# A change to a kernel

A Trainium2 kernel in raw Bass. Each change is traced through the code before it is run; then its result is given, and at the end why.

## The inputs

From the reference program:

~~~python
D_MODEL = 1024
BATCH = 1
SEQ = 512
DEPTH = 2
CHUNK = 64
Q_BLOCK = 128
A_WIDTH = D_MODEL // 2
CONV_WIDTH = 31
B_WIDTH = D_MODEL // 2
LRU_BLOCKS = 8
LRU_BLOCK_DIM = B_WIDTH // LRU_BLOCKS
LRU_CONV_WIDTH = 4
LRU_C = 8.0
IN_WIDTH = 2 * A_WIDTH + 2 * B_WIDTH
DIFF_HEADS = D_MODEL // 128
DIFF_HEAD_DIM = 64
DIFF_V_DIM = 2 * DIFF_HEAD_DIM
QK_WIDTH = DIFF_HEADS * 2 * DIFF_HEAD_DIM
V_WIDTH = DIFF_HEADS * DIFF_V_DIM
ROPE_THETA = 10000.0
D_FF = ((8 * D_MODEL // 3 + 255) // 256) * 256
LN_EPS = 1e-5
DN_ALPHA = (2 * DEPTH) ** 0.25
DN_BETA = (8 * DEPTH) ** -0.25
N_EVEN = (DEPTH + 1) // 2
N_ODD = DEPTH // 2
NEG_INF = -1e30
HEAD_DIM = 64
H_SB = 4
H_FOX = 4
H_MLA = 4
H_DIL = 4
N_HEADS_OUT = H_SB + H_FOX + H_MLA + H_DIL
D_MIX = N_HEADS_OUT * HEAD_DIM
MLA_Q_LORA = 256
MLA_KV_LORA = 128
MLA_NOPE = 64
MLA_ROPE = 32
MLA_V = HEAD_DIM
DIL_BRANCHES = ((128, 1), (512, 4), (2048, 16))
N_BR = len(DIL_BRANCHES)
N_SB = 3 * H_SB * HEAD_DIM
N_GROUPS = 4
TOP_K = 2
def setup_inputs(seed=0):
    out = dict(first_inputs(seed))
    for name, value in second_inputs(seed + 1).items():
        if name != "x":
            out[name + "_2"] = value
    return out
def setup_inputs(seed=0):
    import zlib
    import numpy as np
    out = dict(_drawn_inputs(seed))
    spreads = {}
    factors = {'even_b_in': 3.58,
     'even_conv_b': 4.077,
     'even_cnorm_g': 5.371,
     'even_cnorm_b': 6.999,
     'even_lru_conv_b': 3.647,
     'even_b_a': 42.303,
     'even_b_x': 33.098,
     'odd_subln_g': 5.683,
     'b_forget_2': 8.0,
     'g_cq_2': 8.0,
     'g_ckv_2': 5.064,
     'g_head_2': 3.994,
     'b_group_2': 23.966,
     'b_expert_2': 8.0}
    for name, (base, spread) in spreads.items():
        noise = np.random.default_rng([zlib.crc32(name.encode()), seed]).standard_normal(out[name].shape)
        drawn = base * np.exp(spread * noise) if base else spread * noise
        out[name] = __import__('jax').numpy.asarray(drawn.astype(out[name].dtype))
    for name, factor in factors.items():
        out[name] = (out[name] * factor).astype(out[name].dtype)
    return out
~~~

## The kernel

This version passes the check below. Parts that the changes do not touch are left out, as marked.

~~~python
from contextlib import ExitStack, contextmanager
from dataclasses import dataclass, field
import numpy as np
import concourse.bass as bass
from concourse import mybir
F32 = mybir.dt.float32
F32R = mybir.dt.float32r
U32 = mybir.dt.uint32
I32 = mybir.dt.int32
ALU = mybir.AluOpType
ACT = mybir.ActivationFunctionType
AX = mybir.AxisListType
P = 128
T = 512
D = 1024
DT = D // P
QB = T // P
# ... lines 18 to 35 left out
KEPT = [0, 1, 2, 3, 5]
# ... lines 37 to 45 left out
LAYERS2 = 2
# ... lines 47 to 108 left out
    at, out = 0, {}
# ... lines 110 to 115 left out
class Counts:
    def __init__(self, eng):
        self.eng, self.n, self.turns = eng, {}, []
    def of(self, event, scale=1, more=0):
        total = self.n.get(event, 0) * scale + more
        for reg, per in self.turns:
            if per.get(event):
                total = reg * (per[event] * scale) + total
        return total
    def add(self, event, k=1):
# ... lines 126 to 128 left out
        before = dict(self.n)
# ... lines 130 to 188 left out
def granule_banks(kind, g):
    rows = [[(3, 0)], [(2, 0), (0, 384)], [(1, 0)]][g]
    table = {"diff": M_CHUNK, "sb": M_STRICT}.get(kind, M_TRI)
# ... lines 192 to 208 left out
def buffer_of(kind, who):
    if kind == "diff":
        return who % 2
    return 0 if kind == "dil" else ({"mla": 0, "fox": 2, "sb": 4}[kind] + who) % 2
def stage_of(kinds, jobs, ropes, scores, before):
    s = Stage(jobs, ropes)
    if before:
# ... lines 216 to 218 left out
        s.m0 = before.m0 + sum(u.kind in ("diff", "sb") for u in before.units)
        s.r0 = before.r0 + len(before.ropes)
        s.x0 = before.x0 + len(before.aux)
    for kind, whos in kinds:
        for who in whos:
# ... lines 224 to 226 left out
            else:
                s.units += [Unit(kind, who, granule_banks(kind, g)) for g in range(3)]
                for sub in range(1 if kind == "diff" else 2):
                    row = who if kind == "diff" else {"sb": 0, "fox": 4, "mla": 8}[kind] + 2 * who + sub
                    v = who if kind == "diff" else {"sb": V_SB, "fox": V_FOX, "mla": V_MLA}[kind] + 2 * who + sub
# ... lines 232 to 235 left out
        for bank in unit.banks:
# ... lines 237 to 244 left out
    at = (0, 0)
    for h, head in enumerate(s.heads):
        at = max((scores[head.last] + 1, 1), (value_step(s, head) + 1, 1), (at[0] + at[1], 1 - at[1]))
# ... lines 248 to 268 left out
def value_step(s, head):
# ... lines 270 to 273 left out
    first = {"dil": V_DIL + 8 + head.who - head.who % 2, "fox": V_FOX + 2 * head.who, "sb": V_SB + 2 * head.who}[head.kind]
    return next(t for t, (what, i) in enumerate(s.jobs) if what == "v" and i[0] == first)
def build(nc, a, out):
    es = ExitStack()
    xs_d = nc.dram_tensor("xs_d", (QB, P, D), F32).ap()
    ys_d = nc.dram_tensor("ys_d", (BLOCKS + 1, BLOCK, D), F32).ap()
    kept_d = nc.dram_tensor("kept_d", (QB, P, D), F32).ap()
    xs_all, ys_all = (t.rearrange("b p d -> (b p) d") for t in (xs_d, ys_d))
    with es:
        def sb(name, *shape, dt=F32):
            return es.enter_context(nc.sbuf_tensor("sb_" + name, list(shape), dt))
        def sem(name):
            return es.enter_context(nc.semaphore(name))
        x_tok = sb("x_tok", P, QB, D)
        tabs = sb("tabs", P, 4, T)
        masks = sb("masks", P, M_COLS, dt=F32R)
# ... lines 290 to 296 stand in the diff
        experts = sb("experts", P, 2, 2 * PAIRS + WHOLE, dt=I32)
        source = sb("source", P, BLOCKS, dt=U32)
        front = 8 * SLOT
        arena = es.enter_context(nc.sbuf_tensor(
            "arena", [P, front + 2560 + 1280 + 512 + 1024 + (BIG + 12 + DT) * T + 2 * D], F32))
        base = nc.sbuf_base - 4 * arena.shape[1]
        def at(name, offset, *shape, dt=F32):
            return nc.alloc_sbuf_tensor_at("at_" + name, list(shape), dt, offset=base + 4 * offset)
        ring = at("ring", 0, P, RING, SLOT)
# ... lines 306 to 314 left out
        xh = (at("xh_hi", xh_at, P, DT, T, dt=F32R), at("xh_lo", xh_at + DT * T, P, DT, T, dt=F32R),
# ... lines 316 to 325 left out
        spare_out = at("spare_out", qk_at, P, 2, LAST, D, dt=F32R)
        qk = at("qk", qk_at, P, 16, T)
        oh = xh
        x_flat = x_tok[:, :, :].rearrange("p a t -> p (a t)")
# ... lines 330 to 341 left out
        inv = route[:, :, 0:16]
# ... lines 343 to 347 left out
        after = at("after", gate_at, P, 2, T + 1)
# ... lines 349 to 354 left out
        gb = at("gb", o_at + DT * T, P, 2, D)
        spare_mix = at("spare_mix", big_at, P, 2, LAST, D, dt=F32R)
        spare_ffn = at("spare_ffn", shared_at + 2 * T, P, 2, LAST, D, dt=F32R)
# ... lines 358 to 367 left out
        e_lo = at("e_lo", split_at + SPLIT * CHUNK, P, SPLIT, CHUNK, dt=F32R)
        back = at("back", split_at + 4 * D, P, QB, 2, D)
        x_at = split_at + 2 * SPLIT * CHUNK
        xs = at("xs", x_at, P, D)
        xs_hi = at("xs_hi", x_at + D, P, DT, BLOCK, dt=F32R)
        xs_lo = at("xs_lo", x_at + 2 * D, P, DT, BLOCK, dt=F32R)
        xs_full = at("xs_full", x_at + D, P, DT, BLOCK)
        eh = at("eh", x_at + 3 * D, P, T)
        eh_full = at("eh_full", x_at + 3 * D + T, P, ET, BLOCK)
# ... lines 377 to 382 stand in the diff
        hot_slot = at("hot_slot", x_at, P, 2 * QB, BLOCK, dt=F32R)
        hot_block = at("hot_block", x_at + D, P, 2 * QB, 2 * BLOCKS, dt=F32R)
        divided = at("divided", x_at + D + 256, P, 4, 2 * QB)
        hot_flat = at("hot_flat", x_at + D + 512, P, 2 * QB, BLOCKS)
        reached = at("reached", x_at + D + 768, P, 2 * QB, BLOCKS + 1)
        places = at("places", rest_at, P, QB + 1, 64)
        tally = at("tally", rest_at + 544, P, 512)
        picks = at("picks", rest_at + 512, P, QB, 8, dt=U32)
        sq = shared
# ... lines 392 to 401 left out
        diag3 = x_tok[:, :, :].rearrange("p a t -> p (a t)").rearrange("p (k t) -> p k t", t=P)
# ... lines 403 to 409 left out
        ps = es.enter_context(nc.psum_tensor("ps", [P, 8, T], F32))
# ... lines 411 to 415 left out
        act_hi = sem("act_hi")
        act_split = sem("act_split")
# ... lines 418 to 492 left out
        hot_done = sem("hot_done")
        source_full = sem("source_full")
        xt_full = sem("xt_full")
        xt_out = sem("xt_out")
        tok_kept = sem("tok_kept")
        x_scaled = sem("x_scaled")
        experts_in = sem("experts_in")
        late_in = sem("late_in")
# ... lines 501 to 506 stand in the diff
        raw_full = [sem(f"raw_full{b}") for b in range(DEEP)]
        rounded = sem("rounded")
        halved = sem("halved")
        used = sem("used")
        fed = sem("fed")
        xs_in = sem("xs_in")
        turned = sem("turned")
        xs_rounded = sem("xs_rounded")
# ... lines 515 to 522 left out
        back_in = [sem(f"back_in{q}") for q in range(QB)]
        var_in = sem("var_in")
        root_in = sem("root_in")
        z_done = sem("z_done")
        z_turned = sem("z_turned")
        out_done = sem("out_done")
        def settle(e):
            e.sem_inc(settled, 1)
        def load_tiles(e, c, groups, srcs, width):
            with c.loop(groups, {"group": 1}) as i:
                for b in range(RING):
                    e.wait_ge(slot_split[b], c.of("group", 1, 1))
# ... lines 535 to 537 left out
        def split_act(e, c, width, b, ahead):
            e.wait_ge(w_full[b], c.of("group", 16, 16 + 16 * ahead))
            e.activation(w_hi[:, b % 2, 0:width], ring[:, b, 0:width], ACT.Copy).then_inc(hi_done[b], 1)
        def split_dve(e, c, width, b, ahead):
            e.wait_ge(hi_done[b], c.of("group", 1, 1 + ahead))
            e.tensor_tensor(w_lo[:, b % 2, 0:width], ring[:, b, 0:width], w_hi[:, b % 2, 0:width].bitcast(F32),
                            ALU.subtract).then_inc(slot_split[b], 1)
        def take_tiles(e, c, groups, split, width, take, start=True, end=True, loop=True):
            def group(i, last):
                for b in range(RING):
                    e.wait_ge(tile_done[b], c.of("group", 1, 2))
# ... lines 549 to 566 left out
        def hidden_tiles(e, c, split, take, down, between=None):
            def group(i, last, between=None):
                for b in range(RING):
                    e.wait_ge(tile_done[b], c.of("group", 1, 2))
# ... lines 571 to 575 left out
                    else:
                        down(e, c.of("group", 1, 1), DOWN, spare_ffn, b - 2)
# ... lines 578 to 589 left out
        def mul_tiles(e, c, groups, halves):
            def tile(b):
                e.wait_ge(slot_split[b], c.of("group", 1, 2))
                e.wait_ge(bank_free[b], c.of("group", 1, 1))
# ... lines 594 to 596 left out
            e.wait_ge(act_split, c.of("halves"))
# ... lines 598 to 607 left out
        def mul_part(e, b, bank, halves, part):
            cols = slice(2 * P * part, 2 * P * (part + 1))
            for k in range(DT):
                m = mul3(e, ps[:, bank, cols], k, P, b, halves[0][:, k, cols], halves[1][:, k, cols],
                         part == 0 and k == 0, part == 1 and k == DT - 1)
            return m
        def first_part(e, c, t, halves, split):
            if t == 0:
                e.wait_ge(act_split, c.of("halves", 1, 4))
# ... lines 617 to 619 left out
        def halve_act(e, c, halves, src):
            for j in range(DT):
                e.activation(halves[0][:, j, :], src(j), ACT.Copy).then_inc(act_hi, 1)
        def halve_dve(e, c, halves, src):
            for j in range(DT):
                e.wait_ge(act_hi, c.of("halves", 1, j + 1))
                e.tensor_tensor(halves[1][:, j, :], src(j), halves[0][:, j, :].bitcast(F32), ALU.subtract)\
                    .then_inc(act_split, 1)
            c.add("halves", DT)
        def halve_pe(e, c):
            e.wait_ge(act_split, c.of("halves", 1, DT))
            settle(e)
            c.add("halves", DT)
        def silu_act(e, c, b, j):
            e.wait_ge(hid_done, c.of("hidden", 1, 1))
            c.add("hidden")
            return e.activation(h_raw[:, j % 2, :], ps[:, b, :], ACT.Silu)
        def hidden_dve(e, c, b, j, hi, lo, gate=None):
            e.wait_ge(bank_free[b - 1], c.of("group", 1, 2))
# ... lines 639 to 647 left out
            e.tensor_tensor(lo, h, hi.bitcast(F32), ALU.subtract).then_inc(hid_done, 1)
# ... lines 649 to 655 left out
        def mix_split_act(e, base, t):
            e.wait_ge(w_full[t % RING], 16 * (base + t // RING + 1))
            e.activation(mix_slot(t)[0], ring[:, t % RING, :], ACT.Copy).then_inc(hi_done[t % RING], 1)
        def mix_split_dve(e, base, t):
            hi, lo = mix_slot(t)
            e.wait_ge(hi_done[t % RING], base + t // RING + 1)
            e.tensor_tensor(lo, ring[:, t % RING, :], hi.bitcast(F32), ALU.subtract).then_inc(slot_split[t % RING], 1)
        def tile_split_act(e, t):
            e.wait_ge(w_full[t % RING], 16 * (t // RING + 1))
            e.activation(w_hi[:, t % 2, :], ring[:, t % RING, :], ACT.Copy).then_inc(hi_done[t % RING], 1)
        def tile_split_dve(e, t):
            e.wait_ge(hi_done[t % RING], t // RING + 1)
            e.tensor_tensor(w_lo[:, t % 2, :], ring[:, t % RING, :], w_hi[:, t % 2, :].bitcast(F32), ALU.subtract)\
                .then_inc(slot_split[t % RING], 1)
        def mixer_pe(e, c, after, ahead):
# ... lines 671 to 685 left out
            def part(t, q, sides):
# ... lines 687 to 694 left out
            for t in range(16):
# ... lines 696 to 698 left out
                for k in range(DT):
                    if t == 0 and k % 2 == 0:
                        e.wait_ge(act_split, k + 2)
# ... lines 702 to 720 left out
            for t in range(4):
                e.wait_ge(slot_split[t], base + 2)
                e.wait_ge(act_split, halves + (2 if t < 2 else 4))
# ... lines 724 to 738 left out
            for t in range(4):
                part(t, QB - 1, (1,)).then_inc(tile_done[t], 1)
            for q in range(QB):
                for t in range(4, 8):
                    if q == 0:
                        e.wait_ge(slot_split[t % RING], base + 3)
                        e.wait_ge(act_split, halves + t + 1)
# ... lines 746 to 756 left out
        def mixer_act(e, c, col):
# ... lines 758 to 772 left out
            def x_half(k):
                e.activation(low[0][:, k:k + 2, :], low[2][:, k:k + 2, :], ACT.Copy).then_inc(act_hi, 2)
# ... lines 775 to 785 left out
            for t in range(16):
# ... lines 787 to 793 left out
                if t == 1:
# ... lines 795 to 798 left out
                    e.activation(small[:, 16:20], small[:, 12:16], ACT.Ln, bias=1.0).then_inc(lam_in, 1)
# ... lines 800 to 824 left out
            for k in (4, 6):
                e.activation(low[0][:, k:k + 2, :], root_a[:, k - 4:k - 2, :], ACT.Copy).then_inc(act_hi, 2)
# ... lines 827 to 829 left out
            e.activation(conv[:, 3, :], ps[:, 7, :], ACT.Identity, bias=col("conv_b", 3)).then_inc(conv3_in, 1)
# ... lines 831 to 839 left out
            for j in range(AT):
# ... lines 841 to 843 left out
                e.activation(low[0][:, j, :], conv[:, j, :], ACT.Copy).then_inc(act_hi, 1)
# ... lines 845 to 848 left out
        def mixer_dve(e, c, col):
# ... lines 850 to 877 left out
            def x_half(k):
                e.wait_ge(act_hi, k + 2)
                e.tensor_tensor(low[1][:, k:k + 2, :], low[2][:, k:k + 2, :], low[0][:, k:k + 2, :].bitcast(F32),
                                ALU.subtract).then_inc(act_split, 2)
# ... lines 882 to 946 left out
            for k in (4, 6):
                e.wait_ge(act_hi, DT + k - 2)
                e.tensor_tensor(low[1][:, k:k + 2, :], root_a[:, k - 4:k - 2, :], low[0][:, k:k + 2, :].bitcast(F32),
                                ALU.subtract).then_inc(act_split, 2)
# ... lines 951 to 957 left out
            e.sem_inc(conv2_free, 1)
# ... lines 959 to 973 left out
            for j in range(AT):
                e.wait_ge(act_hi, DT + 4 + j + 1)
                e.tensor_tensor(low[1][:, j, :], conv[:, j, :], low[0][:, j, :].bitcast(F32), ALU.subtract)\
                    .then_inc(act_split, 1)
            c.add("halves", DT)
            for b in range(RING):
                e.sem_inc(bank_free[b], 2)
            c.add("group", 2)
        def row_split_act(e, base, slots, spare, t):
# ... lines 983 to 985 left out
            e.activation(dst, ring[:, b, 0:cols], ACT.Copy).then_inc(hi_done[b], 1)
        def row_split_dve(e, base, slots, spare, t):
# ... lines 988 to 991 left out
            e.tensor_tensor(lo, ring[:, b, 0:cols], hi.bitcast(F32), ALU.subtract).then_inc(slot_split[b], 1)
# ... lines 993 to 1002 left out
        def rows_dve(e, c, slots, spare):
# ... lines 1004 to 1006 left out
            for b in range(RING):
                e.sem_inc(bank_free[b], n // RING)
# ... lines 1009 to 1047 left out
        def quarter(q):
            return slice(q * P, (q + 1) * P)
        def norm_params(n):
            if n < 4:
                name = "mf"[n % 2]
                return [p1[:, COL1[f"{name}{v}{n // 2}"]:COL1[f"{name}{v}{n // 2}"] + DT] for v in "gb"]
            l, which = (n - 4) // 2, 1 + n % 2
            return [p2[:, l * NP2 + COL2[f"ln{which}_{v}"]:l * NP2 + COL2[f"ln{which}_{v}"] + DT] for v in "gb"]
        def sum_dve(e, c, n, prods, q):
            if q < QB - 1:
                e.wait_ge(prod_full, (QB - 1) * prods + q + 1)
            else:
                e.wait_ge(tile_done[RING - 1], c.of("group", 1, 1))
# ... lines 1061 to 1069 left out
        def stats_dve(e, q):
            for s in range(2):
                e.bn_stats(moments[:, q, 6 * s:6 * s + 6], x_tok[:, q, T * s:T * s + T])
            e.drain()
            e.bn_aggr(moments[:, q, 12:14], moments[:, q, 0:12]).then_inc(var_in, 1)
        def root_act(e, n, q):
            e.wait_ge(var_in, QB * n + q + 1)
            e.activation(moments[:, q, 15:16], moments[:, q, 13:14], ACT.Sqrt, bias=consts[:, C_EPS1:C_EPS1 + 1])\
                .then_inc(root_in, 1)
        def scale_dve(e, n, q):
            e.wait_ge(root_in, QB * n + q + 1)
            e.reciprocal(moments[:, q, 14:15], moments[:, q, 15:16])
            e.drain()
            e.tensor_scalar(x_tok[:, q, :], x_tok[:, q, :], moments[:, q, 12:13], moments[:, q, 14:15],
                            ALU.subtract, ALU.mult).then_inc(z_done, 1)
        def turn_pe(e, n, q):
            e.wait_ge(z_done, QB * n + q + 1)
            for half in range(2):
                for j in range(4):
                    m = e.transpose(ps[:, 2 * q + half, quarter(j)], x_tok[:, q, quarter(4 * half + j)], ident)
                m.then_inc(z_turned, 1)
        def feature_act(e, n, q, dst):
            gain, shift = norm_params(n)
            e.wait_ge(z_turned, 2 * (QB * n + q) + 1)
            for j in range(4):
                m = e.activation(dst[:, j, quarter(q)], ps[:, 2 * q, quarter(j)], ACT.Identity,
                                 bias=shift[:, j:j + 1], scale=gain[:, j:j + 1])
            return m
        def feature_dve(e, n, q, dst):
            gain, shift = norm_params(n)
            e.wait_ge(z_turned, 2 * (QB * n + q) + 2)
# ... lines 1101 to 1104 left out
        def halves_act(e, c, n, q, halves):
            full = halves[2]
            feature_act(e, n, q, full)
            e.drain()
            for half in range(2):
                part = slice(4 * half, 4 * half + 4)
                if half:
                    e.wait_ge(turned_dve, QB * n + q + 1)
                e.activation(halves[0][:, part, quarter(q)], full[:, part, quarter(q)], ACT.Copy).then_inc(act_hi, 1)
        def halves_dve(e, c, n, q, halves):
            full = halves[2]
            feature_dve(e, n, q, full).then_inc(turned_dve, 1)
            e.drain()
            for half in range(2):
                part = slice(4 * half, 4 * half + 4)
                e.wait_ge(act_hi, c.of("halves", 1, 2 * q + half + 1))
                e.tensor_tensor(halves[1][:, part, quarter(q)], full[:, part, quarter(q)],
                                halves[0][:, part, quarter(q)].bitcast(F32), ALU.subtract).then_inc(act_split, 1)
# ... lines 1123 to 1133 left out
        def norm_dve(e, c, n, prods, halves):
# ... lines 1135 to 1139 left out
            for q in range(QB):
# ... lines 1141 to 1144 left out
                else:
                    feature_dve(e, n, q, x_feat).then_inc(turned_dve, 1)
            if halves is not None:
                c.add("halves", DT)
        def residual_dve(e, n, piece):
            if piece == 0:
                e.wait_ge(gb_in, 16 * (KEPT.index(n) + 1))
                e.wait_ge(z_turned, 2 * QB * (n + 1))
# ... lines 1153 to 1158 left out
        def norm_pool(e, n):
            e.wait_ge(x_ready, QB * (KEPT.index(n) + 1))
            settle(e)
            e.dma_start(gb[:, :, :].rearrange("p a t -> p (a t)"), a["lnb"][KEPT.index(n) + 1]).then_inc(gb_in, 16)
# ... lines 1163 to 1247 left out
        def job_split_act(e, s, t):
# ... lines 1249 to 1252 left out
            e.activation(w_hi[:, b, :], ring[:, b, :], ACT.Copy).then_inc(job_high[b], 1)
# ... lines 1254 to 1266 left out
        def attend_pe(e, c, s, after, ahead):
# ... lines 1268 to 1273 left out
            def project(t):
                b = t % 2
                if t < 2:
                    if t == 0:
                        e.wait_ge(act_split, halves + DT)
                        settle(e)
                    mul_part(e, b, job_bank(t), xh, 1).then_inc(job_done[b], 1)
# ... lines 1281 to 1327 left out
            def inputs_of(v):
# ... lines 1329 to 1334 left out
                if unit.kind == "sb" and v % 3 == len(units) % 3:
                    e.wait_ge(evicted, s.j0 + 1 + s.jobs.index(("sb", 2 + unit.who)))
# ... lines 1337 to 1383 left out
            def turn(u):
                unit = units[u]
                if unit.kind in ("diff", "sb"):
                    e.wait_ge(mixed, s.m0 + sum(w.kind in ("diff", "sb") for w in units[:u + 1]))
# ... lines 1388 to 1444 left out
            def turn_late(p):
# ... lines 1446 to 1449 left out
                else:
                    e.wait_ge(act_split, halves + DT + p - 1)
                e.wait_ge(o_scaled, DT * s.n + p + 1)
                turn_head(p, late_bank(p))
            def ready(k):
                e.wait_ge(act_split, halves + DT + k + 1)
# ... lines 1456 to 1486 left out
            def first(base):
# ... lines 1488 to 1499 left out
                e.wait_ge(act_split, halves + 2 * DT)
# ... lines 1501 to 1539 left out
        def head_high(e, s, p, gain):
            dst, src_ = head_tile(s, p, 0)
            if p < EARLY:
                e.wait_ge(aux_free, s.aux["head", p] + 1)
                e.activation(dst, src_, ACT.Copy).then_inc(act_hi, 1)
            else:
                late_full(e, s, p)
                e.activation(dst, ps[:, late_bank(p), :], ACT.Copy, scale=gain(tile_of(s, p))).then_inc(act_hi, 1)
        def head_low(e, c, s, p, gain):
            dst, src_ = head_tile(s, p, 1)
            high = head_tile(s, p, 0)[0].bitcast(F32)
            e.wait_ge(act_hi, c.of("halves", 1, p + 1))
            if p < EARLY:
                e.tensor_tensor(dst, src_, high, ALU.subtract).then_inc(act_split, 1)
            else:
                late_full(e, s, p)
                e.scalar_tensor_tensor(dst, ps[:, late_bank(p), :], gain(tile_of(s, p)), high, ALU.mult, ALU.subtract)\
                    .then_inc(act_split, 1)
# ... lines 1558 to 1582 left out
        def head_roots(e, s, h0, h1, bias=0.0):
            return e.activation(inv[:, :, h0:h1], inv[:, :, h0:h1], ACT.Sqrt, bias=bias, scale=per_tile(s) / P)
        def attend_act(e, c, s, gain):
            units, heads, first_block = s.units, s.heads, is_first(s)
            early = per_tile(s) * EARLY
            def exps(v):
# ... lines 1589 to 1601 left out
                for bank in unit.banks:
                    for c0, c1 in bank.rows:
                        at_ = r
                        if unit.kind == "diff":
                            m = e.activation(prob[:, bank.slot, :][:, c0:c1], ps[:, bank.slot, c0:c1], ACT.Exp,
                                             bias=stat[:, v % 4, at_:at_ + 1], accum_out=stat[:, v % 4, 8 + r:9 + r])
                        else:
                            m = e.activation(prob[:, bank.slot, :][:, c0:c1], ps[:, bank.slot, c0:c1], ACT.Exp,
                                             bias=stat[:, v % 4, at_:at_ + 1])
                        r += 1
                m.then_inc(exped, 1)
            def evict(t):
                dst, scale = job_dst(s, t)
# ... lines 1615 to 1623 left out
                e.activation(dst, src_, ACT.Copy, scale=scale).then_inc(evicted, 1)
# ... lines 1625 to 1634 left out
            def forget_gates():
# ... lines 1636 to 1644 left out
                e.activation(g, g, ACT.Ln, bias=1.0).then_inc(kept_gate, 1)
            def latents(step):
# ... lines 1647 to 1649 left out
                if step == 4:
                    e.wait_ge(aux_full, s.aux["sum", 0] + 1)
                    e.activation(inv[:, 0, 0:2 * QB], ps[:, AUX_BANK, 0:2 * QB], ACT.Sqrt,
                                 bias=consts[:, C_EPS2:C_EPS2 + 1]).then_inc(aux_free, 1)
# ... lines 1654 to 1696 left out
        def attend_dve(e, c, s, gain):
# ... lines 1698 to 1766 left out
            def latents(step):
# ... lines 1768 to 1772 left out
                if step in (6, 7):
# ... lines 1774 to 1780 left out
                    if n:
                        e.drain()
                        e.sem_inc(lat_out, 1)
                if step == 9:
# ... lines 1785 to 1794 left out
                    e.sem_inc(gates_done, 1)
# ... lines 1796 to 1837 left out
        def swap_sp(e, s, n):
# ... lines 1839 to 1847 left out
            half = 32 if rows.start == 0 else 16
            for at_ in range(rows.start, rows.stop, half):
                other = at_ + half if (at_ - rows.start) // half % 2 == 0 else at_ - half
                e.dma_start(rope_buffer(s, n)[at_:at_ + half], tile[other:other + half]).then_inc(swapped[n % 2], 16)
# ... lines 1852 to 1860 left out
        def fox_sp(e, s, pair):
            e.wait_ge(evicted, s.j0 + 24 + 2 * pair)
            settle(e)
            for sub in range(2):
                half, h = slice(64 * sub, 64 * sub + 64), 2 * pair + sub
                e.dma_start(fox_q[0:64, h, :], fox_t[half, pair, :]).then_inc(fox_in[pair], 16)
                e.dma_start(fox_k[0:64, h, :], fox_t[half, 2 + pair, :]).then_inc(fox_in[pair], 16)
        def attend_sp(e, c, s):
            for t in range(2):
                e.wait_ge(slot_split[t], c.of("group", 1, 1))
# ... lines 1871 to 1873 left out
            if not is_first(s):
                e.wait_ge(z_done, QB * (2 * s.n + 2))
                settle(e)
                e.dma_start(lat_w[:, :], a["w_lat"][s.n - 1]).then_inc(lat_in, 16)
            for step in range(1, s.steps):
                if step == 4 and not is_first(s):
                    e.wait_ge(x_ready, QB * (3 + s.n))
                    settle(e)
                    for q in range(QB):
                        e.dma_start(kept_d[q], x_tok[:, q, :]).then_inc(x_kept, 16)
# ... lines 1884 to 1891 left out
        def out_sp(e, c, s, src):
            for t in range(DT):
# ... lines 1894 to 1898 left out
                if t == 4 and not is_first(s):
                    e.wait_ge(o_full, s.h0 + len(s.heads))
                    settle(e)
                    for q in range(QB):
                        e.dma_start(x_tok[:, q, :], kept_d[q]).then_inc(x_back, 16)
                e.wait_ge(slot_split[b], c.of("group", 1, t // RING + 1))
# ... lines 1905 to 1929 left out
        def out_dve(e, c, s, gain):
# ... lines 1931 to 1948 left out
            for b in range(RING):
                e.sem_inc(bank_free[b], 2)
            c.add("halves", DT)
            c.add("group", 2)
        RG, RE, RPAD, RMAX, RIDX, RSEL, RV, RW = 0, 4, 24, 32, 40, 44, 48, 64
        ROH, RBOTH, RPLACE = 0, 32, 48
        def route_dve(e, c, l):
# ... lines 1956 to 1975 left out
            e.tensor_copy(route[:, :, RIDX:RIDX + 1], picks[:, :, 0:1]).then_inc(route_in, 1)
# ... lines 1977 to 1993 left out
            e.tensor_tensor(route[:, :, RW:RW + 1], route[:, :, RMAX + 1:RMAX + 2], route[:, :, RMAX:RMAX + 1],
                            ALU.subtract).then_inc(route_in, 1)
# ... lines 1996 to 2092 left out
            e.wait_ge(route_exp, c.of("routes", 2, 2))
# ... lines 2094 to 2103 left out
        def route_act(e, c, l):
            e.wait_ge(route_in, c.of("routes", 2, 1))
            e.activation(route[:, :, RV:RV + GROUPS], route[:, :, RV:RV + GROUPS], ACT.Exp).then_inc(route_exp, 1)
            e.wait_ge(route_in, c.of("routes", 2, 2))
            e.activation(route[:, :, RW:RW + 1], route[:, :, RW:RW + 1], ACT.Exp).then_inc(route_exp, 1)
            c.add("routes")
        def logits_pe(e, l, q):
            e.wait_ge(turned_act, QB * l + q + 1)
            e.wait_ge(turned_dve, QB * (4 + 2 * l) + q + 1)
# ... lines 2113 to 2133 left out
        def tokens_act(e, l):
            for n in range(2 * QB):
                e.wait_ge(xt_full, l * (2 * QB) + n + 1)
                e.copy(x_tok[:, n // 2, T * (n % 2):T * (n % 2) + T], ps[:, 2 + n % 6, :]).then_inc(xt_out, 1)
        def rank_pe(e, c, l):
            e.wait_ge(hot_in, c.of("routes", 1, 1))
# ... lines 2140 to 2260 left out
        def experts_act(e, l):
            def round_(m_, m0, turns):
# ... lines 2263 to 2265 left out
                e.activation(e_hi[:, slot, :], raw[:, raw_slot, :], ACT.Copy).then_inc(rounded, 1)
            def xs_take(b, half, to):
                e.wait_ge(turned, l * 2 * (BLOCKS + 1) + 2 * b + half + 1)
# ... lines 2269 to 2281 left out
            for q in range(QB):
                e.activation(x_tok[:, q, :], x_tok[:, q, :], ACT.Copy, scale=ALPHA).then_inc(x_scaled, 1)
# ... lines 2284 to 2336 left out
        def experts_dve(e, l):
            def halve(m_, m0):
                raw_slot, slot = slot_of(chunk_of(m0)), m0 % SPLIT
                e.wait_ge(rounded, l * STEPS + m_ + 1)
                e.tensor_tensor(e_lo[:, slot, :], raw[:, raw_slot, :], e_hi[:, slot, :].bitcast(F32), ALU.subtract)\
                    .then_inc(halved, 1)
            def xs_halve(b, half):
                e.wait_ge(xs_rounded, l * 2 * (BLOCKS + 1) + 2 * b + half + 1)
                part = slice(4 * half, 4 * half + 4)
                e.tensor_tensor(xs_lo[:, part, :].rearrange("p a t -> p (a t)"), ps[:, 4 + half, :],
                                xs_hi[:, part, :].rearrange("p a t -> p (a t)").bitcast(F32), ALU.subtract)\
# ... lines 2348 to 2351 left out
            def eh_halve(b):
                e.wait_ge(eh_rounded, l * BLOCKS + b + 1)
                e.tensor_tensor(eh_lo[:, :, :].rearrange("p a t -> p (a t)"), ps[:, 6, :],
                                eh_hi[:, :, :].rearrange("p a t -> p (a t)").bitcast(F32), ALU.subtract)\
# ... lines 2356 to 2379 left out
        def experts_sp(e, l):
            def slot_free(n):
# ... lines 2382 to 2384 left out
                elif before >= SWITCH + 8:
                    e.wait_ge(halved, l * STEPS + before - SWITCH - 4 + 1)
                elif before >= SWITCH + 4:
                    e.wait_ge(fed, l * FED + (before - 4) // 2 + 1)
                elif before >= 0:
# ... lines 2390 to 2393 left out
            def expert_of(b, part):
                lane = PART * part
# ... lines 2396 to 2398 left out
            def up_pair(n, at_):
                for p in range(4):
                    for part in range(2):
                        chunk(n + 2 * p + part, a["w_up2"][l, at_[part][0], p], at_[part][1])
            def down_pair(n, at_):
                for p in range(2):
                    for part in range(2):
                        chunk(n + 2 * p + part, a["w_down2"][l, at_[part][0], p], at_[part][1])
# ... lines 2407 to 2419 left out
            here = [expert_of(ORDER[0], part) for part in range(2)]
            up_pair(0, here)
            for b in range(PAIRS - 1):
                coming = [expert_of(ORDER[b + 1], part) for part in range(2)]
# ... lines 2424 to 2436 left out
        def experts_pool(e, l):
            for q in range(QB):
                e.wait_ge(xt_out, l * (2 * QB) + 2 * q + 2)
                settle(e)
                e.dma_start(xs_d[q], x_tok[:, q, :]).then_inc(tok_kept, 16)
            def gather(b):
                at_ = ORDER[b]
                e.indirect_dma_start(xs[:, :], None, xs_all,
                                     bass.IndirectOffsetOnAxis(ap=source[:, at_:at_ + 1], axis=0)).then_inc(xs_in, 16)
# ... lines 2446 to 2449 left out
            gather(0)
            e.wait_ge(turned, l * 2 * (BLOCKS + 1) + 2)
            settle(e)
            gather(1)
            for b in range(BLOCKS - 1):
                e.wait_ge(turned, (l * (BLOCKS + 1) + b) * 2 + 4)
                settle(e)
                gather(min(b + 2, BLOCKS - 1))
                e.wait_ge(y_out, l * (BLOCKS + 1) + b + 1)
                settle(e)
                e.dma_start(ys_d[ORDER[b - 1] + 1 if b else 0], ey[:, :]).then_inc(y_kept, 16)
            for b in range(BLOCKS - 2, BLOCKS):
                e.wait_ge(y_out, l * (BLOCKS + 1) + b + 2)
                settle(e)
                e.dma_start(ys_d[ORDER[b] + 1], ey[:, :]).then_inc(y_kept, 16)
            e.wait_ge(y_kept, ((l + 1) * (BLOCKS + 1) + 1) * 16)
            settle(e)
            for q in range(QB):
                for n in range(2):
# ... lines 2469 to 2529 stand in the diff
        @block.sync
        def _(e):
            c = Counts(e)
            def load(dst, src, s):
                e.dma_start(dst, src).then_inc(s, 16)
            def feed_forward(layer):
                load_tiles(e, c, FT // 2, lambda i, b: a["w_up" if b % 2 else "w_gate"][layer, i * 2 + b // 2], DT * P)
                base = c.of("group")
# ... lines 2538 to 2542 left out
            load(low[2][:, 0:4, :], a["x"][:, 0:4, :], x_in[0])
            load(ring[:, 0, :], a["w_in"][0], w_full[0])
            load(low[2][:, 4:8, :], a["x"][:, 4:8, :], x_in[1])
            load(ring[:, 1, :], a["w_in"][1], w_full[1])
            load(p1[:, :], a["p1"], p1_in)
            load(ring[:, 2, :], a["w_in"][2], w_full[2])
            load(ring[:, 3, :], a["w_in"][3], w_full[3])
            c.add("group", 1)
            load(masks_in[:, :], a["masks"], masks_full)
            load(gates_w[:, :, :], a["gates"], gates_w_in)
            load_tiles(e, c, 1, lambda i, b: a["w_in"][RING + b], DT * P)
            load(diag2[:, :, :], a["diag2"], diag_in)
            load(diag3[:, 0:CONV, :], a["diag3"], diag_in)
            load(consts[:, :], a["consts"], const_in)
            load_tiles(e, c, 1, lambda i, b: a["w_in"][2 * RING + b], DT * P)
            load(tabs[:, :, :], a["tabs"], late_in)
            load(p2[:, 0:NP2], a["p2"][0], late_in)
            load(p2[:, NP2:2 * NP2], a["p2"][1], late_in)
# ... lines 2561 to 2564 left out
            load(x_tok[:, :, :], a["x_tok"], late_in)
            feed_forward(0)
            attend_sp(e, c, stages[0])
            out_sp(e, c, stages[0], a["w_out1"])
            feed_forward(1)
            for l in range(LAYERS2):
                if l:
                    e.wait_ge(halved, l * STEPS)
                attend_sp(e, c, stages[1 + l])
                out_sp(e, c, stages[1 + l], a["w_out2"][l])
                e.wait_ge(tile_done[RING - 1], c.of("group", 1, 1))
# ... lines 2576 to 2584 stand in the diff
            c = Counts(e)
            for s in (*tile_done, *slot_split, *bank_free):
                e.sem_inc(s, 1)
            e.sem_inc(hid_done, 2)
            e.sem_inc(used, SPLIT)
            def feed_forward(n):
                c.add("halves", DT)
                mul_tiles(e, c, FT // 2, high)
                seen = 2 + c.of("hidden")
# ... lines 2594 to 2610 left out
            def hidden_first():
                for t in range(2):
                    first_part(e, c, t, high, lambda b: (slot_split[b], c.of("group", 1, 2)))
            mixer_pe(e, c, lambda q: turn_pe(e, 0, q), hidden_first)
            feed_forward(1)
            attend_pe(e, c, stages[0], lambda q: turn_pe(e, 2, q), hidden_first)
            feed_forward(3)
            e.wait_ge(late_in, 4 * 16)
            settle(e)
            for l in range(LAYERS2):
                attend_pe(e, c, stages[1 + l], lambda q: norm_route_pe(e, l, q), lambda: None)
# ... lines 2622 to 2629 stand in the diff
            def col(name, j=0):
                return p1[:, COL1[name] + j:COL1[name] + j + 1]
            def ahead():
                for b in range(2):
                    split_act(e, c, DT * P, b, 0)
            def jobs_ahead(s):
                for t in range(2):
                    job_split_act(e, s, t)
            def feed_forward(n):
# ... lines 2639 to 2644 left out
                norm_act(e, c, n, xh)
# ... lines 2646 to 2656 left out
            for l in range(LAYERS2):
# ... lines 2658 to 2666 left out
        def _(e):
# ... lines 2668 to 2676 left out
            def feed_forward(n, prods):
# ... lines 2678 to 2684 left out
                norm_dve(e, c, n, prods, xh)
# ... lines 2686 to 2694 left out
            for l in range(LAYERS2):
# ... lines 2696 to 2703 left out
        def _(e):
# ... lines 2705 to 2711 left out
            e.sem_inc(blank, 1)
            e.wait_ge(conv_full, 1)
            settle(e)
            e.dma_start(gb[:, :, :].rearrange("p a t -> p (a t)"), a["lnb"][0]).then_inc(gb_in, 16)
            for n in range(3):
                norm_pool(e, n)
            for l in range(LAYERS2):
# ... lines 2719 to 2721 left out
def constants():
# ... lines 2723 to 2748 left out
    def angles(half):
        inv = np.float32(10000.0) ** (-np.arange(half, dtype=np.float32) / np.float32(half))
# ... lines 2751 to 2757 left out
def by_tile(w, cols=P):
    *lead, k, n = w.shape
    m = len(lead)
    w = w.reshape(*lead, k // P, P, n // cols, cols)
    w = np.transpose(w, (*range(m), m + 2, m + 1, m, m + 3))
    return np.ascontiguousarray(w).reshape(*lead, n // cols, P, (k // P) * cols)
def by_row(w):
    *lead, k, n = w.shape
    return np.ascontiguousarray(w).reshape(*lead, k // P, P, n)
def by_chunk(w):
    l, n, k, cols = w.shape
    w = w.reshape(l, n, k // (2 * P), 2, P, cols).transpose(0, 1, 2, 4, 3, 5)
    return np.ascontiguousarray(w).reshape(l, n, k // (2 * P), P, 2 * cols)
def by_pair(w):
    *lead, k, n = w.shape
    w = np.swapaxes(w.reshape(*lead, k // (2 * P), 2, P, n), -3, -2)
    return np.ascontiguousarray(w).reshape(*lead, k // (2 * P), P, 2 * n)
def by_column(v):
    return v.reshape(-1, P).T
def pack(parts):
    return np.ascontiguousarray(np.concatenate(parts, axis=1))
def lay_out(i):
# ... lines 2780 to 2783 left out
    b_in = g["even_b_in"][0].reshape(16, P)[order].reshape(-1)
# ... lines 2785 to 2789 left out
    taps = g["even_conv_w"][0].reshape(CONV, AT, P)
# ... lines 2791 to 2802 left out
    at = {"sb": 0, "fox": 768, "f": 1536, "cq": 1540, "ckv": 1796, "kr": 1924, "dil": 1956}
    misc = np.zeros((LAYERS2, D, P), np.float32)
# ... lines 2805 to 2808 left out
    w_in2 = np.concatenate([cut("cq", 0, 256), cut("ckv", 0, 128), misc, cut("dil", 0, 768), cut("dil", 768, 768),
                            cut("sb", 0, 256), cut("sb", 256, 256), cut("fox", 0, 256), cut("fox", 256, 256)], axis=2)
    v2 = np.concatenate([cut("dil", 1536, 768), cut("sb", 512, 256), cut("fox", 512, 256)], axis=2)
# ... lines 2812 to 2814 left out
    ukv = g["w_ukv_2"].reshape(LAYERS2, P, 4, 2, 64)
    w_lat = np.concatenate([g["w_uq_2"].reshape(LAYERS2, 2, P, 4 * ROPE1).transpose(0, 2, 1, 3).reshape(LAYERS2, P, -1),
                            ukv[:, :, :, 0, :].reshape(LAYERS2, P, 256), ukv[:, :, :, 1, :].reshape(LAYERS2, P, 256)],
                           axis=2)
    b_f = np.zeros((LAYERS2, P, 1), np.float32)
# ... lines 2820 to 2822 left out
    p2 = np.stack([pack([by_column(g["g_cq_2"][l]), by_column(g["g_ckv_2"][l]), by_column(g["g_head_2"][l]),
                         by_column(g["ln1_g_2"][l]), by_column(g["ln1_b_2"][l]), by_column(g["ln2_g_2"][l]),
                         by_column(g["ln2_b_2"][l]), b_f[l],
                         router[l].reshape(DT, P, 20).transpose(1, 0, 2).reshape(P, DT * 20),
                         np.broadcast_to(router_b[l][None, :], (P, 20))]) for l in range(LAYERS2)])
    lnb = [np.concatenate([g[f"{w}_ln_{v}"][l] for v in ("g", "b")]) for l in range(DEPTH) for w in ("mix", "ffn")]
    lnb += [np.concatenate([g[f"ln{n}_{v}_2"][l] for v in ("g", "b")]) for l in range(LAYERS2) for n in (2,)]
    return {
        "lnb": np.ascontiguousarray(np.broadcast_to(np.stack(lnb)[:, None, :], (len(KEPT) + 1, P, 2 * D))),
        "x_tok": np.ascontiguousarray(g["x"][0].reshape(QB, P, D).transpose(1, 0, 2)),
        "x": np.ascontiguousarray(g["x"][0].T.reshape(DT, P, T).transpose(1, 0, 2)),
        "p1": p1, "p2": p2, "consts": consts, "masks": masks, "tabs": tabs, "gates": gates,
        "diag2": diag2, "diag3": diag3,
        "w_in": np.ascontiguousarray(w_in), "w_out": by_row(g["even_w_out"][0])[MIX_ROWS],
        "w_gate": by_tile(g["ffn_w_gate"]), "w_up": by_tile(g["ffn_w_up"]), "w_down": by_row(g["ffn_w_down"]),
        "w_job1": np.ascontiguousarray(w_job1), "w_out1": by_row(g["odd_w_out"][0])[TILES1],
        "w_job2": np.ascontiguousarray(w_job2), "w_lat": np.ascontiguousarray(w_lat),
        "w_out2": np.ascontiguousarray(by_row(g["w_out_2"])[:, TILES2]), "w_up2": by_chunk(np.concatenate([g["w1_2"], g["w3_2"]], axis=3)),
        "w_down2": by_chunk(g["w2_2"]),
    }
def kernel(**inputs):
    import concourse.bacc as bacc
    from concourse.bass_utils import run_bass_kernel_spmd
    nc = bacc.Bacc("TRN2", target_bir_lowering=False, num_devices=1)
    arrays = lay_out(inputs)
    a = {name: nc.dram_tensor(name, v.shape, F32, kind="ExternalInput").ap() for name, v in arrays.items()}
    out = nc.dram_tensor("out", (P, QB, D), F32, kind="ExternalOutput").ap()
# ... lines 2850 to 2853 stand in the diff
~~~

## The check

Each version is built for the chip and then run in the instruction-level simulator with its race detector on. The run must end, and the outputs must be finite and agree with the reference within bounds. A version can fail by a data race, a semaphore race, a deadlock, NaN or inf, wrong values, a read of memory that it has not written, or a refusal by the build. The simulator fills memory that was never written with NaN and refuses most reads of bytes that still belong to an earlier tile. The race detector takes semaphore waits and drains, with what follows from them, as order. Queue order serves between TensorE's matmuls and transposes, except in the row-tile case below; on another engine it does not order a compute instruction's write after an earlier compute instruction's read, whatever the distance. It also counts as data races, when nothing orders them, two engines on one PSUM bank and 32-partition quadrant, reads included; two matmuls from different row tiles of one tiling mode into one bank and quadrant; and two Pool instructions in which different Q7 cores both read or both write the same 16 partitions, the cores being counted from each operand's start partition. A wait on an engine's compute instruction covers its earlier compute instructions. Most reads of SBUF or PSUM bytes last written under another tensor's name are refused, padding included.

## Change 1, to the kernel above

~~~diff
--- before.py
+++ after.py
@@ -290,7 +290,7 @@
         consts = sb("consts", P, C_COLS)
         p1 = sb("p1", P, NP1)
         p2 = sb("p2", P, LAYERS2 * NP2)
-        moments = sb("moments", P, QB, 16)
+        moments = sb("moments", P, QB, 20)
         small = sb("small", P, 40)
         route = sb("route", P, QB, 96)
         slots = sb("slots", P, QB, 2, dt=U32)
@@ -377,6 +377,7 @@
         eh_hi = at("eh_hi", x_at + 3 * D + T, P, ET, BLOCK, dt=F32R)
         eh_lo = at("eh_lo", x_at + 3 * D + 2 * T, P, ET, BLOCK, dt=F32R)
         ey = at("ey", x_at + 3 * D + 3 * T, P, D)
+        done = at("done", 0, P, QB, DT, P)
         zeros = at("zeros", o_at + 3328, P, 256)
         x_feat = at("x_feat", x_at + 4 * D + 3 * T, P, DT, T)
         rest_at = x_at + 8 * D + 3 * T
@@ -501,6 +502,8 @@
         prod_full = sem("prod_full")
         turned_act = sem("turned_act")
         turned_dve = sem("turned_dve")
+        turned_act2 = sem("turned_act2")
+        inverse = sem("inverse")
         gb_in = sem("gb_in")
         x_ready = sem("x_ready")
         out_ready = sem("out_ready")
@@ -2469,61 +2472,100 @@
                     e.indirect_dma_start(back[:, q, n, :], None, ys_all,
                                          bass.IndirectOffsetOnAxis(ap=slots[:, q, n:n + 1], axis=0))\
                         .then_inc(back_in[q], 16)
+        def combined_tiles(l, q):
+            return 4 if q == QB - 1 else 6
+        def combined_to(l, q):
+            if l < LAYERS2 - 1:
+                return xh[2][:, :, quarter(q)]
+            return done[:, q, :, :]
+        def scaled_act(e, n, q):
+            e.wait_ge(inverse, QB * (n // 2 - 2) + q + 1)
+            e.activation(x_tok[:, q, :], x_tok[:, q, :], ACT.Identity, bias=moments[:, q, 16:17],
+                         scale=moments[:, q, 14:15]).then_inc(z_done, 1)
         def combine_act(e, c, l):
             n, more = 5 + 2 * l, l < LAYERS2 - 1
+            gain, shift = norm_params(n)
+            def features(q):
+                e.wait_ge(z_turned, 2 * (QB * n + q) + 1)
+                for j in range(combined_tiles(l, q)):
+                    if j == 4:
+                        e.wait_ge(z_turned, 2 * (QB * n + q) + 2)
+                    m = e.activation(combined_to(l, q)[:, j, :], ps[:, 2 * q + j // 4, quarter(j % 4)], ACT.Identity,
+                                     bias=shift[:, j:j + 1], scale=gain[:, j:j + 1])
+                if not more:
+                    m.then_inc(out_ready, 1)
+                    return
+                m.then_inc(turned_act2, 1)
+                e.drain()
+                for half in range(2):
+                    part = slice(4 * half, 4 * half + 4)
+                    if half:
+                        e.wait_ge(turned_dve, QB * n + q + 1)
+                    e.activation(xh[0][:, part, quarter(q)], xh[2][:, part, quarter(q)], ACT.Copy).then_inc(act_hi, 1)
             if more:
                 for t in range(2):
                     job_split_act(e, stages[2 + l], t)
-            root_act(e, n, 0)
             for q in range(QB):
-                if q + 1 < QB:
-                    root_act(e, n, q + 1)
-                if more:
-                    halves_act(e, c, n, q, xh)
+                if q:
+                    features(q - 1)
+                root_act(e, n, q)
+                scaled_act(e, n, q)
+            features(QB - 1)
             if more:
                 c.add("halves", DT)
         def combine_dve(e, c, l):
             n, more = 5 + 2 * l, l < LAYERS2 - 1
-            def gather(q):
-                e.wait_ge(x_scaled, QB * (l + 1))
-                e.wait_ge(back_in[q], (l + 1) * 32)
-                e.scalar_tensor_tensor(x_tok[:, q, :], back[:, q, 0, :], route[:, q, RW + 5:RW + 6], x_tok[:, q, :],
+            gain, shift = norm_params(n)
+            def gather(q, k):
+                if k == 0:
+                    e.wait_ge(x_scaled, QB * (l + 1))
+                    e.wait_ge(back_in[q], (l + 1) * 32)
+                e.scalar_tensor_tensor(x_tok[:, q, :], back[:, q, k, :], route[:, q, RW + 5 + k:RW + 6 + k], x_tok[:, q, :],
                                        ALU.mult, ALU.add)
-                e.drain()
-                e.scalar_tensor_tensor(x_tok[:, q, :], back[:, q, 1, :], route[:, q, RW + 6:RW + 7], x_tok[:, q, :],
-                                       ALU.mult, ALU.add)
-                e.drain()
-                stats_dve(e, q)
-            def final(q):
+            def invert(q):
                 e.wait_ge(root_in, QB * n + q + 1)
                 e.reciprocal(moments[:, q, 14:15], moments[:, q, 15:16])
-                e.scalar_tensor_tensor(x_tok[:, q, :], x_tok[:, q, :], moments[:, q, 12:13], gb[:, 0, :], ALU.subtract,
-                                       ALU.mult)
                 e.drain()
-                e.scalar_tensor_tensor(x_tok[:, q, :], x_tok[:, q, :], moments[:, q, 14:15], gb[:, 1, :], ALU.mult,
-                                       ALU.add).then_inc(out_ready, 1)
+                e.tensor_scalar(moments[:, q, 16:17], moments[:, q, 12:13], moments[:, q, 14:15], -1.0, ALU.mult,
+                                ALU.mult).then_inc(inverse, 1)
+            def features(q):
+                e.wait_ge(z_turned, 2 * (QB * n + q) + 2)
+                for j in range(combined_tiles(l, q), DT):
+                    m = e.tensor_scalar(combined_to(l, q)[:, j, :], ps[:, 2 * q + 1, quarter(j - 4)], gain[:, j:j + 1],
+                                        shift[:, j:j + 1], ALU.mult, ALU.add)
+                if not more:
+                    m.then_inc(out_ready, 1)
+                    return
+                m.then_inc(turned_dve, 1)
+                e.drain()
+                e.wait_ge(turned_act2, QB * l + q + 1)
+                for half in range(2):
+                    part = slice(4 * half, 4 * half + 4)
+                    e.wait_ge(act_hi, c.of("halves", 1, 2 * q + half + 1))
+                    e.tensor_tensor(xh[1][:, part, quarter(q)], xh[2][:, part, quarter(q)],
+                                    xh[0][:, part, quarter(q)].bitcast(F32), ALU.subtract).then_inc(act_split, 1)
             if more:
                 for t in range(2):
                     job_split_dve(e, stages[2 + l], t)
-            else:
-                e.wait_ge(gb_in, 16 * (len(KEPT) + 1))
-            gather(0)
             for q in range(QB):
-                if q + 1 < QB:
-                    gather(q + 1)
-                if more:
-                    scale_dve(e, n, q)
-                    if q:
-                        halves_dve(e, c, n, q - 1, xh)
+                gather(q, 0)
+                if q:
+                    invert(q - 1)
                 else:
-                    final(q)
+                    e.drain()
+                gather(q, 1)
+                e.drain()
+                stats_dve(e, q)
+                if q:
+                    features(q - 1)
+            invert(QB - 1)
+            features(QB - 1)
             if more:
-                halves_dve(e, c, n, QB - 1, xh)
                 c.add("halves", DT)
         def combine_pe(e, c, l):
             e.wait_ge(y_out, (l + 1) * (BLOCKS + 1))
             for q in range(QB):
-                if q == QB - 1:
+                if q == QB - 1 and l < LAYERS2 - 1:
                     jobs_first_pe(e, c, stages[2 + l])
                 turn_pe(e, 5 + 2 * l, q)
         block = es.enter_context(nc.Block())
@@ -2576,9 +2618,9 @@
                 settle(e)
                 experts_sp(e, l)
             for q in range(QB):
-                e.wait_ge(out_ready, q + 1)
+                e.wait_ge(out_ready, 2 * q + 2)
                 settle(e)
-                load(out[:, q, :], x_tok[:, q, :], out_done)
+                load(out[:, q, :], done[:, q, :, :].rearrange("p j t -> p (j t)"), out_done)
             e.wait_ge(out_done, 16 * QB)
         @block.tensor
         def _(e):
@@ -2622,8 +2664,7 @@
                 tokens_pe(e, l)
                 rank_pe(e, c, l)
                 experts_pe(e, l)
-                if l < LAYERS2 - 1:
-                    combine_pe(e, c, l)
+                combine_pe(e, c, l)
         @block.scalar
         def _(e):
             c = Counts(e)
@@ -2850,4 +2891,4 @@
     build(nc, a, out)
     r = run_bass_kernel_spmd(nc, [arrays], core_ids=[0])
     y = np.asarray(r.results[0]["out"])
-    return np.ascontiguousarray(y.transpose(1, 0, 2)).reshape(1, T, D)
+    return np.ascontiguousarray(y.reshape(P, QB, DT, P).transpose(1, 3, 2, 0)).reshape(1, T, D)
~~~

### Trace

1. The diff, in order.
- `moments` goes from 16 to 20 columns per quarter, 64 bytes more per partition.
- `done` is a new view at arena offset 0, QB*DT*P = 4096 floats, on bytes where `ring` also starts.
- New semaphores are `turned_act2` and `inverse`.
- `combined_tiles` gives ACT 6 feature tiles (4 in the last quarter) and DVE the remainder. `combined_to` picks `xh[2]` or `done`. `scaled_act` moves the normalisation to ACT.
- `combine_act` and `combine_dve` are rewritten over `x_tok`, `moments` 12 to 16, PSUM banks 2q and 2q+1, and `z_done`, `turned_dve`, `act_hi`, `act_split`, `out_ready`.
- `combine_pe` now also runs in the last layer, without `jobs_first_pe` there.
- SP waits for `out_ready` at 2q+2 and stores `done`. The host transposes the result.

2. DVE order in `combine_dve`. For q=0 it runs gather(0,0), drain, gather(0,1), drain, stats(0). For q=1 it runs gather(1,0), invert(0), gather(1,1), drain, stats(1), features(0). Is gather(1,1) safe after gather(1,0), since both touch `x_tok[:, 1, :]` with no visible drain between them? The drain inside `invert(0)` stands between them. The q=2 and q=3 trips have the same drain in invert(1) and invert(2). After the loop come invert(3) and features(3). Closed.

3. `invert`: `reciprocal` writes column 14, `e.drain()` follows, and `tensor_scalar` then computes mean * inverse * -1.0 into column 16. Column 12 comes from `bn_aggr`, also before that drain. One scalar is a [P,1] pointer and the other an fp32 immediate, which VectorE takes. Column 16 exists because the width is 20. ACT then computes x*inverse - mean*inverse, the right value. Its wait is QB*(n//2-2)+q+1: n=5 gives 1..4 and n=7 gives 5..8. These match four increments per layer. That wait also covers the gathers and `bn_stats` reads of `x_tok`, so the in-place ACT write is ordered.

4. Deadlock question, layer 0. ACT root_act(0) needs stats(0), and scaled_act(0) needs invert(0), which DVE reaches after gather(1,0) and which needs root_in(0). PE turns quarter 0 on `z_done`. ACT features(0) increments `turned_act2`, does half 0, then waits for `turned_dve`. DVE features(0) increments `turned_dve` before waiting for `turned_act2` or `act_hi`. ACT then finishes and reaches root_act(1), whose var_in came from stats(1) before DVE features(0). DVE proceeds to invert(1). The middle trip q=2 repeats this with features(1). The last trip calls invert(3), which needs root_act(3); ACT issues that after features(2), and DVE features(2) does not wait for anything later. No cycle appears in the printed lines. The body of `jobs_first_pe` is left out; its place before turn 3 is unchanged.

5. PSUM use by the two feature paths. `turn_pe(e, n, q)` writes half 0 to bank 2q and half 1 to bank 2q+1. ACT's loop now runs `for j in range(combined_tiles(l, q))` and reads `ps[:, 2 * q + j // 4, quarter(j % 4)]`. For q=0, j=0..3 read bank 0, and j=4,5 read bank 1 at columns 0:256. DVE's loop is `range(combined_tiles(l, q), DT)`, so j=6,7, reading `ps[:, 2 * q + 1, quarter(j - 4)]`: bank 1, columns 256:512. Both use all 128 partitions. Are these accesses to bank 1 ordered against each other?

6. Test of that order for q=0. Before j=4, ACT waits only `z_turned` at 2*(QB*n+0)+2. DVE waits the same value before j=6. Both waits point at PE. ACT's completion signals for these tiles are `turned_act2` (layer 0) and `out_ready` (layer 1), each given after the last tile. DVE waits for `turned_act2` only after its own two PSUM reads, and nothing on DVE waits for `out_ready`. In the other direction, DVE signals `turned_dve` after its reads, and ACT waits for it only at half 1 of the `xh[0]` copy, after its j=4,5 reads. Earlier waits on `root_in`, `inverse` and `var_in` concern work before either feature loop. Nothing orders ACT's bank 1 reads with DVE's bank 1 reads.

7. Is disjoint-column, read-only access harmless? The Trainium skill's page on PSUM states that two engines on one bank and 32-partition quadrant at the same time raise the collision error, ScalarE read against VectorE read included, even on disjoint columns. The check counts reads too. The old split gave ACT bank 2q and DVE bank 2q+1, which are different banks. The new one shares bank 1 for q=0, bank 3 for q=1 and bank 5 for q=2. For q=3, `combined_tiles` returns 4, so ACT stays on bank 6 and DVE on bank 7, and that quarter is clean. `l` is ignored by `combined_tiles`, so both layers hold the fault.

8. `out_ready` question: could ACT's increments for quarters 0 and 1 together meet the wait of 2? ACT features(1) follows scaled_act(1), which waits inverse(1), and DVE issues that after features(0). So ACT's second increment follows DVE's first. Conversely, DVE features(1) needs turn 1, which needs scaled_act(1), after ACT features(0). The waits 2, 4, 6, 8 each need both increments of their quarter. Closed.

9. `done` coverage: ACT tiles 0..5 and DVE 6..7 for q=0..2, then 0..3 and 4..7 for q=3, so every byte that SP loads is written under that name. In layer 1 no job splits run in `combine_act`, and `ring` gets no new load there. Where `raw` lies is left out, so its overlap is not shown.

10. Host side: `done` is [feature p, q, j, token]; reshape (P, QB, DT, P) with transpose (1, 3, 2, 0) gives q, token, j, p, the row-major T by D order. `norm_params(7)` gives l=1 and `ln2`, as wanted. PE's waits for n=7 are `z_done` 29..32, fed by `scaled_act`. Closed.

11. Weighing: counts, values and completion hold in the printed lines. The fault is the shared bank 2q+1 between ACT tiles 4,5 and DVE tiles 6,7. It holds by happens-before on every schedule and is met first in layer 0 at q=0, on bank 1. The forecast is a data race by PSUM bank conflict.

Verdict before the run: it fails with a data race (chance of passing: 4 in 100).

### Result

The version failed with a data race.

~~~text
PsumBankConflict: PSUM bank conflict (core 0): Activation READ(ps) and the earlier DVE READ(ps) both use PSUM bank 1, partitions 0-31, and nothing orders them: the earlier instruction is DVE instruction #1466 and engine Activation is only synchronized with DVE instructions through #1460.
Prior Instruction I-20052 : DVE TensorScalarPtr out=[dt.float32@at_xh_full_55_set+3584:[[4096, 128], [1, 128]]] in=[dt.float32@ps_set+896:[[4096, 128], [1, 128]], dt.float32@sb_p2_set+34:[[448, 128], [1, 1]], dt.float32@sb_p2_set+42:[[448, 128], [1, 1]]] op0=AluOpType.mult reverse0=False op1=AluOpType.add reverse1=False apply_transpose=False is_tensor_scalar_addr=False is_scalar_tensor_tensor=False is_tensor_tensor_scan=False negate_second_output=False  update:S[turned_dve]++1
Current Instruction I-16874 : ACT Activation wait:S[z_turned]>=42 out=[dt.float32@at_xh_full_55_set+2048:[[4096, 128], [1, 128]]] in=[dt.float32@ps_set+512:[[4096, 128], [1, 128]], dt.float32@sb_p2_set+39:[[448, 128], [1, 1]], dt.float32@sb_p2_set+31:[[448, 128], [1, 1]], 0] func=ActivationFunctionType.Identity 
~~~

## Trying a fix

Steps 5 to 7 found this fault. On bank 1, DVE #1466, I-20052, reads tile 7 at 896, and ACT's I-16874 reads tile 4 at 512. Its wait, `z_turned` 42 = 2*(5*4+0)+2, orders PE only. ACT needs a wait for DVE's last tile before j=4, in both layers; this keeps the 6/2 split.

~~~diff
--- before.py
+++ after.py
@@ -2491,4 +2491,8 @@
                     if j == 4:
                         e.wait_ge(z_turned, 2 * (QB * n + q) + 2)
+                        if more:
+                            e.wait_ge(turned_dve, QB * n + q + 1)
+                        else:
+                            e.wait_ge(out_ready, 2 * q + 1)
                     m = e.activation(combined_to(l, q)[:, j, :], ps[:, 2 * q + j // 4, quarter(j % 4)], ACT.Identity,
                                      bias=shift[:, j:j + 1], scale=gain[:, j:j + 1])
~~~

DVE signals `turned_dve` or `out_ready` on tile 7 without needing ACT's tiles of that quarter, so no cycle arises. In layer 1, `out_ready` 2q+1 counts both engines' earlier quarters plus DVE's current one; ACT's own increment follows the wait, and DVE's next one needs turn q+1, which follows ACT's `scaled_act`. Quarter 3 shares no bank. The remaining risk is a hidden fault in layer 1: `done` over `ring`, or left-out lines. Chance of passing: 82 in 100.

The patched version passed the check.

The run confirms that the patch cures the fault: the version passes the check, which is the simulator's, and was not run on a chip. Both branches of the new wait lie in this one run. The shared bank needs an order in one direction or the other; the patch puts ACT's tiles after DVE's. In quarters 0 to 2 it gives up the overlap of ACT's tiles 4 and 5 with DVE's tiles 6 and 7; the 6/2 split stays.

## Why change 1 failed

The rule that decides the case stands in the check and on the Trainium skill's PSUM page: two engines on one bank and quadrant conflict unless something orders them, reads and disjoint columns included. Before the change, layer 1 had no such pair, since `final` worked on `x_tok` without reading PSUM; in layer 0 the separate banks named in step 7 protected the two paths. The PSUM reads of `feature_dve` are left out, so its bank 2q+1 is inferred from its wait for the second `z_turned` count, which `turn_pe` gives after writing that bank. On a chip (not run), reads that overlap raise `PSUM_COLLISION` and mostly return wrong data; whether they overlap depends on timing.

The trace in hindsight. The forecast of the trace was right, and steps 5 to 7 decided it. Step 4 has one false sentence: the last trip, q=3, calls invert(2), and invert(3) comes after the loop, as step 2 says; its finding of no cycle does not depend on this. The recount agrees on the shared banks 1, 3 and 5, on `inverse` 1..4 and 5..8, and on `z_done` 29..32 for n=7. The patched version keeps the `inverse` chain, the `done` view, the host transpose and the paired `out_ready` counts, so its pass supports steps 3, 8, 9 and 10 and the finding of step 4. Step 9 left the overlap of `done` with `raw` open, and step 4 the body of `jobs_first_pe`, because those lines are left out; the pass shows no fault from either under the check.

To carry over. When a split of PSUM tiles between two engines is moved, compute the bank and the 32-partition quadrants of each tile on both sides of the new boundary. If a bank and quadrant are shared, look for a wait, or a chain of waits, that puts one engine's access after the other's. A wait of both on the same PE count does not do so, and reads of disjoint columns need the order too.
